# Adaptive-norm transformer block with retention heads, differential heads and an MLP

A Trainium2 kernel in raw Bass, and a series of changes to it. Each change is traced through the code, then its result is given.

The kernel streams 400 weight chunks through a four-slot `raw` ring that SP fills; ACT rounds each chunk into `w_hi`, and the vector engine subtracts to get `w_lo`. TensorE runs three products per block from the high and low parts, and `hi_ready`, `lo_ready` and `chunk_done` each count chunks in order. Before the heads, 64 ada rows in a four-slot ring are dotted with the activated conditioning vector to give shift and scale, while GPSIMD normalises token columns with `normed`. Each head phase projects the next head's q, k and v, and the gate for retention heads 5 to 7, while stage functions finish earlier heads. The output projection and the MLP groups follow, with residuals accumulated in `xy`.

## The inputs

The reference program's inputs, by name, type and shape:

~~~text
x: float32 [1, 512, 2048]
c: float32 [1, 2048]
w_ada: float32 [1, 2048, 12288]
b_ada: float32 [1, 12288]
norm1_w: float32 [1, 2048]
norm2_w: float32 [1, 2048]
w_in: float32 [1, 2048, 7168]
ret_gn_w: float32 [1, 1024]
diff_lq1: float32 [1, 64]
diff_lk1: float32 [1, 64]
diff_lq2: float32 [1, 64]
diff_lk2: float32 [1, 64]
diff_subln_w: float32 [1, 1024]
w_out: float32 [1, 2048, 2048]
w_mlp1: float32 [1, 2048, 8192]
w_mlp2: float32 [1, 8192, 2048]
final_norm_w: float32 [2048]
~~~

## The kernel

This version passes the check below. Parts that the changes do not touch are left out, as marked.

~~~python
from contextlib import ExitStack
import numpy as np
import concourse.bass as bass
from concourse import mybir
F32 = mybir.dt.float32
F32R = mybir.dt.float32r
BF16 = mybir.dt.bfloat16
ALU = mybir.AluOpType
ACT = mybir.ActivationFunctionType
AX_X = mybir.AxisListType.X
P128 = 128
D = 2048
TOK = 512
KT = D // P128
TB = TOK // P128
HD = 128
NRET = 8
NDIF = 8
DQK = HD // 2
FF = 4 * D
HALF = D // 2
NORM_EPS = 1e-6
GN_EPS = 1e-5
LAM_INIT = 0.8 - 0.6
QK_SCALE = float(DQK) ** -0.5
BIG = 3.0e38
SQUARE_TOP = 1.8446e19
MEAN_TOP = 2.658e36
LN_SCALE = 2.0 ** -64
BLOCKS = 8
CHUNK = BLOCKS * P128
NRAW = 4
NW = 2
NADA = 4
MLP_GROUPS = FF // P128 // BLOCKS
EARLY = 4
FIRST = KT
C_DIF = FIRST + 6 * EARLY + 8 * (NRET - 1 - EARLY)
C_OUT = C_DIF + 6 * NDIF
C_MLP = C_OUT + 2 * KT
PER_GROUP = 4 * BLOCKS
N_CHUNKS = C_MLP + PER_GROUP * MLP_GROUPS
A_RET = 4 * KT
N_ADA = 12 * KT
ADA_6 = (1, 1, 1, 2, 1, 2)
ADA_8 = (1,) * 8
STRIP = [0, 512, 896, 1152]
STRIPS = 1280
ROWS = [0, 128, 384, 768]
V_B1, V_B, V_N1, V_N2, V_FIN, V_HEAD = 0, 32, 96, 112, 128, 144
N_VEC = 160
class Count:
    def __init__(self, base, *terms):
        self.base, self.terms = base, terms
    def __add__(self, n):
        return Count(self.base + n, *self.terms)
    def value(self, per=1, add=0):
        total = self.base // per + add
        for factor, register in self.terms:
            assert factor % per == 0
            total = (factor // per) * register + total
        return total
    def place(self, ring):
        assert all(factor % ring == 0 for factor, _ in self.terms)
        return self.base % ring
    def above(self, n):
        return bool(self.terms) or self.base >= n
def block_kernel(nc, x_t, c, ada, weights, vecs, lams, rot, decay, ident_in, mask_in, out):
    with ExitStack() as ctx:
        def sb(name, shape, dt=F32):
            return ctx.enter_context(nc.sbuf_tensor(name, shape, dt))
        def sem(name):
            return ctx.enter_context(nc.semaphore(name))
        raw = sb("raw", [P128, NRAW, CHUNK])
        w_hi = sb("w_hi", [P128, NW, CHUNK], F32R)
        w_lo = sb("w_lo", [P128, NW, CHUNK], F32R)
        act_hi = sb("act_hi", [P128, KT, TOK], F32R)
        act_lo = sb("act_lo", [P128, KT, TOK], F32R)
        xy = sb("xy", [P128, KT, TOK])
        vec = sb("vec", [P128, N_VEC])
# ... lines 81 to 96 left out
        def pair(i):
            return scratch[:, i:i + 2, :]
        sq, hf, hm = pair(0), pair(2), pair(4)
        ssq, r_all, diag = scratch[:, 6], scratch[:, 7], scratch[:, 8]
# ... lines 101 to 105 left out
        def sbh(name, shape, dt=F32):
            return heads.enter_context(nc.sbuf_tensor(name, shape, dt))
        ada_sb = sbh("ada_sb", [P128, NADA, HALF])
        silu_c = sbh("silu_c", [P128, D])
        rot_sb = sbh("rot_sb", [P128, 2, TOK])
        decay_sb = sbh("decay_sb", [P128, TOK])
        q_t = sbh("q_t", [P128, TOK])
        k_t = sbh("k_t", [P128, TOK])
        v_t = sbh("v_t", [P128, TOK])
        v_tok = sbh("v_tok", [P128, TB, P128])
        v_sum = sbh("v_sum", [P128, TB])
        v_mean = sbh("v_mean", [P128, TB])
        strips = sbh("strips", [P128, STRIPS])
        prob = sbh("prob", [P128, 2, STRIPS])
        mask_f = sbh("mask_f", [P128, P128])
        mask = sbh("mask", [P128, P128], BF16)
        ident_b = sbh("ident_b", [P128, P128], BF16)
        top = sbh("top", [P128, 8])
        ntop = sbh("ntop", [P128, 8])
        total = sbh("total", [P128, 8])
        rtotal = sbh("rtotal", [P128, 8])
        r_first = sbh("r_first", [P128, 4])
        lam_in = sbh("lam_in", [P128, 4, DQK])
        lam_prod = sbh("lam_prod", [P128, 2, DQK])
        lam_sum = sbh("lam_sum", [P128, 2])
        lam_exp = sbh("lam_exp", [P128, 2])
        neg_lam = sbh("neg_lam", [P128, 1])
        heads.close()
        u_hi = sb("u_hi", [P128, BLOCKS, TOK], F32R)
        u_lo = sb("u_lo", [P128, BLOCKS, TOK], F32R)
        relu = sb("relu", [P128, 2, TOK])
        usq = sb("usq", [P128, 2, TOK])
        bank = [ctx.enter_context(nc.psum_tensor(f"bank{i}", [P128, TOK], F32)) for i in range(8)]
        ps_a, ps_b, ps_c, ps_d = bank[4:8]
        c_landed, vec_landed = sem("c_landed"), sem("vec_landed")
        lam_landed, ident_landed, mask_landed = sem("lam_landed"), sem("ident_landed"), sem("mask_landed")
        rot_landed, decay_landed = sem("rot_landed"), sem("decay_landed")
        raw_landed = [sem(f"raw_landed{i}") for i in range(NRAW)]
        ada_landed = [sem(f"ada_landed{i}") for i in range(NADA)]
        x_landed = [sem(f"x_landed{i}") for i in range(KT // 2)]
        hi_ready, lo_ready, chunk_done = sem("hi_ready"), sem("lo_ready"), sem("chunk_done")
        const_ready, setup_ready = sem("const_ready"), sem("setup_ready")
        silu_ready, dot_done = sem("silu_ready"), sem("dot_done")
        mod_summed, mod_ready, scale_ready = sem("mod_summed"), sem("mod_ready"), sem("scale_ready")
        modr_summed, modr_ready = sem("modr_summed"), sem("modr_ready")
        lam_dotted, lam_exped, lam_ready = sem("lam_dotted"), sem("lam_exped"), sem("lam_ready")
        sq_ready, ssq_ready = sem("sq_ready"), sem("ssq_ready")
        mean_done, tok_v_ready, tok_r_ready = sem("mean_done"), sem("tok_v_ready"), sem("tok_r_ready")
        diag_ready, spread_done, r_all_ready = sem("diag_ready"), sem("spread_done"), sem("r_all_ready")
        hf_ready, hm_ready = sem("hf_ready"), sem("hm_ready")
        act_hi_ready, act_ready = sem("act_hi_ready"), sem("act_ready")
# ... lines 157 to 172 left out
        z_ready, z_turned, tile_ready = sem("z_ready"), sem("z_turned"), sem("tile_ready")
        scaled_v, scaled_s = sem("scaled_v"), sem("scaled_s")
        out_written = sem("out_written")
        block = ctx.enter_context(nc.Block())
        @block.sync
        def _(sp):
            def load_raw(s):
                r = s.place(NRAW)
                if s.above(NRAW):
                    sp.wait_ge(lo_ready, s.value(1, 1 - NRAW))
                sp.dma_start(raw[:, r], weights[s.value()]).then_inc(raw_landed[r], 16)
            def load_ada(a):
                r = a.place(NADA)
                if a.above(NADA):
                    sp.wait_ge(dot_done, a.value(1, 1 - NADA))
                sp.dma_start(ada_sb[:, r], ada[a.value()]).then_inc(ada_landed[r], 16)
            def load_phase(h, s0, slots):
                part = 0
                for j in range(len(slots)):
                    load_raw(s0 + (j + 2))
                    for _ in range(2 * slots[j]):
                        load_ada(Count(A_RET - 16 + part, (16, h)) if not isinstance(h, int)
                                 else Count(A_RET - 16 + 16 * h + part))
                        part += 1
                    if j == 2 and (not isinstance(h, int) or h < NRET):
                        sp.wait_ge(strips_ready, h)
                        sp.dma_start(decay_sb[:], decay[h]).then_inc(decay_landed, 16)
            sp.dma_start(silu_c[:], c.partition_broadcast(P128)).then_inc(c_landed, 16)
            for p in range(KT // 2):
                sp.dma_start(xy[:, 2 * p:2 * p + 2], x_t[:, 2 * p:2 * p + 2]).then_inc(x_landed[p], 16)
            for p in range(KT // 2):
                for a in range(8 * p, 8 * p + 8):
                    load_ada(Count(a))
                    if a % 8 in (2, 5):
                        load_raw(Count(2 * p + (a % 8) // 4))
            load_raw(Count(FIRST))
            load_raw(Count(FIRST + 1))
            for h in range(1, EARLY + 1):
                load_phase(h, Count(FIRST + 6 * (h - 1)), ADA_6)
            with sp.Fori(EARLY + 1, NRET) as h:
                load_phase(h, Count(C_DIF - 8 * NRET, (8, h)), ADA_8)
            sp.wait_ge(k_ready, NRET)
            sp.dma_start(rot_sb[:, 0], rot[1, 0]).then_inc(rot_landed, 16)
            sp.dma_start(rot_sb[:, 1], rot[1, 1]).then_inc(rot_landed, 16)
            load_phase(NRET, Count(C_DIF), ADA_6)
            with sp.Fori(0, 10) as i:
                for j in range(4):
                    load_raw(Count(C_DIF + 8 + j, (4, i)))
            for s in range(C_OUT, C_OUT + 12):
                if s >= C_OUT + 4:
                    p = s - C_OUT - 4
                    sp.wait_ge(act_ready, KT + 2 * p + 2)
                    sp.dma_start(xy[:, 2 * p:2 * p + 2], x_t[:, 2 * p:2 * p + 2]).then_inc(x_landed[p], 16)
                load_raw(Count(s))
            with sp.Fori(0, (N_CHUNKS - C_OUT - 12) // 4) as i:
                for j in range(4):
                    load_raw(Count(C_OUT + 12 + j, (4, i)))
            for tb in range(TB):
                if tb < 3:
                    sp.wait_ge(scaled_v, tb + 1)
                else:
                    sp.wait_ge(scaled_s, 1)
                sp.dma_start(out[tb * P128:(tb + 1) * P128, :].rearrange("p (k f) -> p k f", f=P128),
                             xy[:, :, tb * P128:(tb + 1) * P128]).then_inc(out_written, 16)
            sp.wait_ge(out_written, 16 * TB)
        @block.tensor
        def _(pe):
            def split_products(pairs, s):
                w = s.place(NW)
                pe.wait_ge(hi_ready, s.value(1, 1))
                for i, acc, hi, lo, first, _, ready in pairs:
                    if ready is not None:
# ... lines 245 to 247 left out
                    pe.matmul(acc[:], stationary, lo, start=False, stop=False)
                pe.wait_ge(lo_ready, s.value(1, 1))
                for i, acc, hi, _, _, last, _ in pairs:
                    mm = pe.matmul(acc[:], w_lo[:, w, i * P128:(i + 1) * P128], hi, start=False, stop=last)
                mm.then_inc(chunk_done, 1)
            def tile_chunk(s, b, half):
                split_products([(i, bank[b], act_hi[:, 8 * half + i], act_lo[:, 8 * half + i],
                                 half == 0 and i == 0, half == 1 and i == BLOCKS - 1, None)
                                for i in range(BLOCKS)], s)
            def first_chunk(k):
                split_products([(i, bank[i], act_hi[:, k], act_lo[:, k], k == 0, k == KT - 1,
                                 (act_ready, k + 1) if i == 0 else None) for i in range(BLOCKS)], Count(k))
            def quad_chunk(s, j, ready0):
                split_products([(i, bank[i % 4], act_hi[:, 2 * j + i // 4], act_lo[:, 2 * j + i // 4],
                                 j == 0 and i < 4, j == 7 and i >= 4,
                                 (act_ready, ready0 + 2 * j + i // 4 + 1) if i % 4 == 0 else None)
                                for i in range(BLOCKS)], s)
            def token_scale(n):
                pe.wait_ge(ssq_ready, [KT, 2 * KT, 3 * KT][n - 1])
                for tb in range(TB):
                    mm = pe.matmul(ps_a[:, tb:tb + 1], ssq[:, tb * P128:(tb + 1) * P128], inv_d[:], start=True, stop=True)
                mm.then_inc(mean_done, 1)
                if n < 3:
                    pe.wait_ge(diag_ready, n)
                    pe.matmul(ps_b[:], ones[:], diag, start=True, stop=True).then_inc(spread_done, 1)
# ... lines 273 to 289 left out
            def dif_scores1(hp):
                pe.wait_ge(q_ready, hp + 1)
                pe.wait_ge(k_ready, hp + 1)
                pe.wait_ge(ve_ready, hp)
                dif_scores(hp, [(3, (ps_a, ps_b), 0), (2, (ps_c, ps_d), 0)], scores_done)
            def dif_scores2(hp):
                pe.wait_ge(prob_ready, hp - NRET + 1)
                dif_scores(hp, [(1, (ps_a, ps_b), 0), (0, (ps_a, ps_b), 256)], scores2_done)
            def turn_v(hp):
                pe.wait_ge(v_ready, hp + 1)
                for tb in range(TB):
                    mm = pe.transpose(ps_d[:, tb * P128:(tb + 1) * P128], v_t[:, tb * P128:(tb + 1) * P128], ident[:])
                mm.then_inc(v_turned, 1)
# ... lines 303 to 317 left out
            def head_var(hp):
                pe.wait_ge(sq_head_ready, hp + 1)
                pe.matmul(ps_c[:], inv_hd[:], sq_head, start=True, stop=True).then_inc(var_done, 1)
            ret_stage = {0: ret_scores, 1: turn_v, 2: head_out, 3: head_var}
            dif_stage = {0: dif_scores1, 1: dif_scores2, 2: turn_v, 3: turn_diff, 4: head_out, 5: head_var}
            def project(h, s0, slots, stage):
                for j in range(slots):
                    late = j == 0 and stage is ret_stage
# ... lines 326 to 362 left out
            def up_tile(g, t, q, s):
                pe.wait_ge(bank_free[t], 4 * g + 4)
                pe.wait_ge(relu_ready, 8 * g + 4 * q + t - 3)
                for half in range(2):
                    tile_chunk(s + half, t, half)
            def down_tile(g, t, q, s, first_wait):
                pe.wait_ge(bank_free[t], 4 * g + 4 + q)
                split_products([(i, bank[t], u_hi[:, i], u_lo[:, i], i == 0, i == BLOCKS - 1,
                                 (u_ready, 8 * g + i + 1) if first_wait else None) for i in range(BLOCKS)], s)
            def up_group(g, s0):
                with pe.Fori(0, 2) as q:
                    for t in range(4):
                        up_tile(g, t, q, Count(s0.base + 2 * t, *s0.terms, (8, q)))
            def down_group(g, s0):
                with pe.Fori(0, 4) as q:
                    for t in range(4):
                        down_tile(g, t, q, Count(s0.base + t, *s0.terms, (4, q)), t == 0)
# ... lines 380 to 408 left out
        def _(act):
            def round_w(s):
                r, w = s.place(NRAW), s.place(NW)
                act.wait_ge(raw_landed[r], 16 * s.value(NRAW, 1))
                if s.above(NW):
                    act.wait_ge(chunk_done, s.value(1, 1 - NW))
                nc.scalar.activation(w_hi[:, w], raw[:, r], ACT.Copy).then_inc(hi_ready, 1)
            def spread(n):
                act.wait_ge(spread_done, n)
                nc.scalar.activation(r_all, ps_b[:], ACT.Copy).then_inc(r_all_ready, 1)
            def modulated_hi(n, k, n_scale):
                act.wait_ge(scale_ready, n_scale)
                act.wait_ge(hf_ready, KT * n + k + 1)
                shift = mod1[:, k, 1:2] if n == 0 else modr[:, 1, k:k + 1]
                nc.scalar.activation(act_hi[:, k], hf[:, k % 2], ACT.Identity, bias=shift,
                                     scale=amul[:, n, k:k + 1]).then_inc(act_hi_ready, 1)
            def square_x(m, x_wait):
                act.wait_ge(*x_wait)
                if m % KT >= 2:
                    act.wait_ge(ssq_ready, m - 1)
                nc.scalar.activation(sq[:, m % 2], xy[:, m % KT], ACT.Square).then_inc(sq_ready, 1)
            def take_gate(h, source, s_end):
                act.wait_ge(chunk_done, s_end.value())
                to = xy[:, NRET + h] if isinstance(h, int) else xy[:, bass.ds(h + NRET, 1)].squeeze(1)
                nc.scalar.activation(to, source[:], ACT.Silu).then_inc(gate_ready, 1)
            def take_v(h, s_end):
                act.wait_ge(chunk_done, s_end.value())
                nc.scalar.activation(v_t[:], bank[2][:], ACT.Copy).then_inc(v_ready, 1)
            def take_v_tok(hp):
                act.wait_ge(v_turned, hp + 1)
                nc.scalar.activation(v_tok[:].rearrange("p a b -> p (a b)"), ps_d[:], ACT.Copy).then_inc(v_tok_ready, 1)
# ... lines 440 to 452 left out
            def square_o(hp):
                act.wait_ge(o_ready, hp + 1)
                nc.scalar.activation(sq_head, o_sb, ACT.Square).then_inc(sq_head_ready, 1)
# ... lines 456 to 476 left out
            def softmax1(hp):
                softmax(hp, [(3, (ps_a, ps_b), 0), (2, (ps_c, ps_d), 0)], ntop_ready, prob_ready)
            def softmax2(hp):
                softmax(hp, [(1, (ps_a, ps_b), 0), (0, (ps_a, ps_b), 256)], ntop2_ready, prob2_ready)
                second_term(hp)
            ret_stage = {1: centre_v, 2: take_o, 3: rough_root}
            dif_stage = {0: softmax1, 1: softmax2, 2: take_v_tok, 4: square_o, 5: rough_root}
            def head(h, s0, slots, stage):
                for j in range(slots):
                    round_w(s0 + (j + 1))
# ... lines 487 to 496 left out
            act.wait_ge(c_landed, 16)
            nc.scalar.activation(silu_c[:], silu_c[:], ACT.Silu).then_inc(silu_ready, 1)
            for m in range(KT):
                square_x(m, (x_landed[m // 2], 16))
# ... lines 501 to 559 left out
            def take_u(g, i, t, s_end):
                n = 8 * g + i
                act.wait_ge(chunk_done, s_end.value())
                if not isinstance(n, int) or n >= 2:
                    act.wait_ge(u_ready, n - 1)
# ... lines 565 to 567 left out
            def up_quad(g, q, s0):
                for t in range(4):
                    for half in range(2):
                        round_w(s0 + (2 * t + half + 1))
                    take_u(g, 4 * q + t, t, s0 + (2 * t + 2))
            def down_group(s0):
                with act.Fori(0, 4) as q:
                    for t in range(4):
                        round_w(Count(s0.base + t + 1, *s0.terms, (4, q)))
            for t in range(4):
                take_u(0, t, t, Count(C_MLP + 8))
# ... lines 579 to 595 left out
                                     scale=vec[:, V_FIN + m:V_FIN + m + 1]).then_inc(z_ready, 1)
            act.wait_ge(tok_r_ready, 3)
            act.wait_ge(tile_ready, KT)
            last = xy[:, :, 3 * P128:]
            nc.scalar.activation(last, last, ACT.Copy, scale=tok_r[:, 3:4]).then_inc(scaled_s, 1)
        @block.vector
        def _(dve):
            def rest_w(s):
                r, w = s.place(NRAW), s.place(NW)
                dve.wait_ge(hi_ready, s.value(1, 1))
                nc.vector.tensor_tensor(w_lo[:, w], raw[:, r], w_hi[:, w].bitcast(F32), ALU.subtract).then_inc(lo_ready, 1)
            def dot_ada(a, to):
                r = a.place(NADA)
                dve.wait_ge(ada_landed[r], 16 * a.value(NADA, 1))
                half = r % 2
                nc.vector.tensor_tensor_reduce(ada_sb[:, r], ada_sb[:, r], silu_c[:, half * HALF:(half + 1) * HALF],
                                               1.0, 0.0, ALU.mult, ALU.add, to).then_inc(dot_done, 1)
            def modulation1(p):
                for k in range(2 * p, 2 * p + 2):
                    for e in range(4):
                        dot_ada(Count(4 * k + e), part1[:, k, e // 2, e % 2:e % 2 + 1])
                ks = slice(2 * p, 2 * p + 2)
                dve.wait_ge(dot_done, 8 * p + 8)
                nc.vector.tensor_tensor(sum1[:], part1[:, ks, :, 0], part1[:, ks, :, 1], ALU.add).then_inc(mod_summed, 1)
                dve.wait_ge(mod_summed, p + 1)
                bias = vec[:, V_B1 + 4 * p:V_B1 + 4 * p + 4].rearrange("p (a b) -> p a b", b=2)
                nc.vector.tensor_tensor(mod1[:, ks], sum1[:], bias, ALU.add).then_inc(mod_ready, 1)
                dve.wait_ge(mod_ready, p + 1)
                nc.vector.scalar_tensor_tensor(amul[:, 0, ks], mod1[:, ks, 0], 1.0,
                                               vec[:, V_N1 + 2 * p:V_N1 + 2 * p + 2], ALU.add, ALU.mult)\
                    .then_inc(scale_ready, 1)
            def token_scale(n):
                dve.wait_ge(mean_done, n)
                nc.vector.tensor_scalar(tok_v[:], ps_a[:, 0:TB], NORM_EPS, None, ALU.add).then_inc(tok_v_ready, 1)
                dve.wait_ge(tok_r_ready, n)
                if n < 3:
                    nc.vector.tensor_tensor(diag.rearrange("p (a b) -> p a b", a=TB),
                                            ident[:].unsqueeze(1).broadcast_to([P128, TB, P128]),
                                            tok_r[:].unsqueeze(2).broadcast_to([P128, TB, P128]), ALU.mult)\
                        .then_inc(diag_ready, 1)
            def modulated_rest(n, k):
                dve.wait_ge(scale_ready, k // 2 + 1 if n == 0 else KT // 2 + 1)
                dve.wait_ge(hf_ready, KT * n + k + 1)
                shift = mod1[:, k, 1:2] if n == 0 else modr[:, 1, k:k + 1]
                nc.vector.tensor_scalar(hm[:, k % 2], hf[:, k % 2], amul[:, n, k:k + 1], shift, ALU.mult, ALU.add)\
                    .then_inc(hm_ready, 1)
                dve.wait_ge(hm_ready, KT * n + k + 1)
                dve.wait_ge(act_hi_ready, 2 * KT * n + k + 1)
                nc.vector.tensor_tensor(act_lo[:, k], hm[:, k % 2], act_hi[:, k].bitcast(F32), ALU.subtract)\
                    .then_inc(act_ready, 1)
            def sum_square(m):
                dve.wait_ge(sq_ready, m + 1)
                if m % KT:
                    dve.wait_ge(ssq_ready, m)
                    nc.vector.tensor_tensor(ssq, ssq, sq[:, m % 2], ALU.add).then_inc(ssq_ready, 1)
                else:
                    nc.vector.tensor_copy(ssq, sq[:, m % 2]).then_inc(ssq_ready, 1)
            def rotate(h, src, s_end, read, ready, to, dif):
                n = 2 * h + (1 if ready is k_ready else 0)
                dve.wait_ge(chunk_done, s_end.value())
                if ready is k_ready:
                    dve.wait_ge(q_ready, h + 1)
                dve.wait_ge(rot_landed, 64 if dif else 32)
                cos, sin = rot_sb[:, 0], rot_sb[:, 1]
                nc.vector.tensor_tensor(rot_a, src[:], cos, ALU.mult)
# ... lines 661 to 671 left out
            def rotate_q(h, s_end, dif):
                rotate(h, bank[0], s_end, q_read, q_ready, q_t, dif)
            def rotate_k(h, s_end, dif):
                rotate(h, bank[1], s_end, k_read, k_ready, k_t, dif)
            def decay_strips(hp):
                dve.wait_ge(scores_done, hp + 1)
                dve.wait_ge(decay_landed, 16 * hp + 16)
                for jb, (acc, at) in enumerate([(ps_a, 0), (ps_b, 0), (ps_c, 0), (ps_c, 256)]):
                    n = TOK - jb * P128
                    op = nc.vector.tensor_tensor(strips[:, STRIP[jb]:STRIP[jb] + n], acc[:, at:at + n],
                                                 decay_sb[:, 0:n], ALU.mult)
                op.then_inc(strips_ready, 1)
            def means_of_v(hp):
                dve.wait_ge(v_turned, hp + 1)
                nc.vector.reduce_sum(v_sum[:], ps_d[:].rearrange("p (a b) -> p a b", a=TB), AX_X).then_inc(v_summed, 1)
                dve.wait_ge(v_summed, hp + 1)
                nc.vector.tensor_scalar(v_mean[:], v_sum[:], -1.0 / HD, None, ALU.mult).then_inc(v_mean_ready, 1)
            def var_eps(hp):
                dve.wait_ge(var_done, hp + 1)
                nc.vector.tensor_scalar(ve, ps_c[:], GN_EPS, BIG, ALU.add, ALU.min).then_inc(ve_ready, 1)
            def finish_ret(hp):
                dve.wait_ge(rs_ready, hp + 1)
                dve.wait_ge(gate_ready, hp + 1)
                if isinstance(hp, int):
                    weight, to, gate = vec[:, V_HEAD + hp:V_HEAD + hp + 1], xy[:, hp], xy[:, NRET + hp]
                else:
                    weight = vec[:, bass.ds(hp + V_HEAD, 1)]
                    to, gate = xy[:, bass.ds(hp, 1)].squeeze(1), xy[:, bass.ds(hp + NRET, 1)].squeeze(1)
                nc.vector.scalar_tensor_tensor(y_part, o_sb, weight, rs1, ALU.mult, ALU.mult).then_inc(y_part_ready, 1)
                dve.wait_ge(y_part_ready, hp + 1)
                nc.vector.tensor_tensor(to, y_part, gate, ALU.mult).then_inc(y_ret_ready, 1)
            def clamp_o(hp):
                dve.wait_ge(o_done, hp + 1)
                nc.vector.tensor_scalar(o_sb, ps_a[:], SQUARE_TOP, -SQUARE_TOP, ALU.min, ALU.max).then_inc(o_ready, 1)
# ... lines 706 to 712 left out
            def row_tops(hp, blocks, scores, found, ready):
                dve.wait_ge(scores, hp + 1 if scores is scores_done else hp - NRET + 1)
                for ib, banks, at in blocks:
                    n = (ib + 1) * P128
# ... lines 717 to 723 left out
            def tops1(hp):
                row_tops(hp, [(3, (ps_a, ps_b), 0), (2, (ps_c, ps_d), 0)], scores_done, top_ready, ntop_ready)
            def tops2(hp):
                row_tops(hp, [(1, (ps_a, ps_b), 0), (0, (ps_a, ps_b), 256)], scores2_done, top2_ready, ntop2_ready)
# ... lines 728 to 734 left out
            def combine(hp):
                dve.wait_ge(second_ready, hp - NRET + 1)
                for ib in range(TB):
                    cols = slice(ROWS[ib], ROWS[ib] + (ib + 1) * P128)
                    op = nc.vector.scalar_tensor_tensor(prob[:, 0, cols], prob[:, 0, cols], rtotal[:, ib:ib + 1],
                                                        prob[:, 1, cols], ALU.mult, ALU.add)
                op.then_inc(diff_ready, 1)
            def diff_strips(hp):
                dve.wait_ge(diff_turned, hp - NRET + 1)
                for acc, at, n in ((ps_a, STRIP[0], 512), (ps_b, STRIP[1], 384), (ps_c, STRIP[2], 384)):
                    op = nc.vector.tensor_copy(strips[:, at:at + n], acc[:, 0:n])
                op.then_inc(strips_ready, 1)
            def modulation_rest(a, part):
                for e in range(2):
                    dot_ada(a + e, partr[:, part, e:e + 1])
            def modulation_sum(n, col):
                dve.wait_ge(dot_done, 16 * n + A_RET)
                nc.vector.tensor_tensor(sumr[:], partr[:, :, 0], partr[:, :, 1], ALU.add).then_inc(modr_summed, 1)
                dve.wait_ge(modr_summed, n)
                flat = modr[:].rearrange("p a b -> p (a b)")
                to = flat[:, bass.ds(col, 8)] if not isinstance(col, int) else flat[:, col:col + 8]
                bias = vec[:, bass.ds(col + V_B, 8)] if not isinstance(col, int) else vec[:, V_B + col:V_B + col + 8]
                nc.vector.tensor_tensor(to, sumr[:], bias, ALU.add).then_inc(modr_ready, 1)
            def head_ret(h, s0, slots, dif=False):
                part = 0
                for j in range(len(slots)):
                    rest_w(s0 + (j + 1))
                    for _ in range(slots[j]):
                        a = Count(A_RET - 16 + 16 * h + 2 * part) if isinstance(h, int) else \
                            Count(A_RET - 16 + 2 * part, (16, h))
                        modulation_rest(a, part)
                        part += 1
                    if j == 0:
                        decay_strips(h - 1)
                    if j == 1:
                        means_of_v(h - 1)
                        if not isinstance(h, int) or h > 1:
                            finish_ret(h - 2)
                    if j == 2:
                        rotate_q(h, s0 + 2, dif)
                    if j == 3:
                        var_eps(h - 1)
                    if j == 4:
                        rotate_k(h, s0 + 4, dif)
                modulation_sum(h, 8 * h - 8)
            def head_dif(h, s0):
                for j in range(6):
                    rest_w(s0 + (j + 1))
                    if j == 0:
                        tops1(h - 1)
                    if j == 1:
                        tops2(h - 1)
                        if isinstance(h, int) and h == NRET + 1:
                            finish_ret(h - 2)
                        else:
                            finish_dif(h - 2)
                        factors(h - 1)
                    if j == 2:
                        combine(h - 1)
                        rotate_q(h, s0 + 2, True)
                    if j == 3:
                        diff_strips(h - 1)
                    if j == 4:
                        clamp_o(h - 1)
                        rotate_k(h, s0 + 4, True)
                    if j == 5:
                        var_eps(h - 1)
            nc.vector.memset(ones[:], 1.0).then_inc(const_ready, 1)
            nc.vector.memset(inv_d[:], 1.0 / D).then_inc(const_ready, 1)
            nc.vector.memset(inv_hd[:], 1.0 / HD).then_inc(const_ready, 1)
            dve.wait_ge(ident_landed, 16)
            dve.wait_ge(mask_landed, 16)
            nc.vector.tensor_copy(ident_b[:], ident[:]).then_inc(const_ready, 1)
            nc.vector.tensor_copy(mask[:], mask_f[:]).then_inc(setup_ready, 1)
            for m in range(KT):
                sum_square(m)
            rest_w(Count(0))
            token_scale(1)
            dve.wait_ge(vec_landed, 16)
            dve.wait_ge(silu_ready, 1)
            modulation1(0)
            modulated_rest(0, 0)
            modulated_rest(0, 1)
            for p in range(KT // 2):
                rest_w(Count(2 * p + 1))
                if p < KT // 2 - 1:
                    modulation1(p + 1)
                rest_w(Count(2 * p + 2))
                if p < KT // 2 - 1:
                    modulated_rest(0, 2 * p + 2)
                    modulated_rest(0, 2 * p + 3)
                if p == 3:
                    dve.wait_ge(lam_landed, 16)
                    for e in range(2):
                        op = nc.vector.tensor_tensor_reduce(lam_prod[:, e], lam_in[:, 2 * e], lam_in[:, 2 * e + 1], 1.0, 0.0,
                                                            ALU.mult, ALU.add, lam_sum[:, e:e + 1])
                    op.then_inc(lam_dotted, 1)
                    dif_w = vec[:, V_HEAD + NRET:V_HEAD + NRET + NDIF]
                    nc.vector.tensor_scalar(dif_w, dif_w, 1.0 - LAM_INIT, None, ALU.mult).then_inc(setup_ready, 1)
            dve.wait_ge(lam_exped, 1)
            nc.vector.tensor_scalar(neg_lam[:], lam_exp[:, 1:2], lam_exp[:, 0:1], LAM_INIT, ALU.subtract, ALU.subtract)\
                .then_inc(lam_ready, 1)
            rotate_q(0, Count(FIRST), False)
            rotate_k(0, Count(FIRST), False)
            for h in range(1, EARLY + 1):
                head_ret(h, Count(FIRST + 6 * (h - 1)), ADA_6)
            with dve.Fori(EARLY + 1, NRET) as h:
                head_ret(h, Count(C_DIF - 8 * NRET, (8, h)), ADA_8)
            head_ret(NRET, Count(C_DIF), ADA_6, dif=True)
            dve.wait_ge(modr_ready, NRET)
            nc.vector.scalar_tensor_tensor(amul[:, 1], modr[:, 2], 1.0, vec[:, V_N2:V_N2 + KT], ALU.add, ALU.mult)\
                .then_inc(scale_ready, 1)
            head_dif(NRET + 1, Count(C_DIF + 6))
            with dve.Fori(0, 3) as i:
                for e in range(2):
                    head_dif(2 * i + (NRET + 2 + e), Count(C_DIF + 12 + 6 * e, (12, i)))
            def split_y(k):
                dve.wait_ge(act_hi_ready, KT + k + 1)
                nc.vector.tensor_tensor(act_lo[:, k], xy[:, k], act_hi[:, k].bitcast(F32), ALU.subtract).then_inc(act_ready, 1)
            split_y(0)
            split_y(1)
            hp = NRET + NDIF - 1
            for j in range(8):
                rest_w(Count(C_OUT + j + 1))
                if j == 0:
                    tops1(hp)
# ... lines 861 to 874 left out
                if j < 7:
                    split_y(2 * j + 2)
                    split_y(2 * j + 3)
            def residual(part, m, t, s_end):
                dve.wait_ge(chunk_done, s_end.value())
                if isinstance(m, int):
                    to, gate_col = xy[:, m], modr[:, part, m:m + 1]
# ... lines 882 to 884 left out
            def residual_out(m, s_end):
                dve.wait_ge(x_landed[m // 2], 32)
                residual(0, m, m % 4, s_end)
# ... lines 888 to 905 left out
            def rest_u(g, i, t):
# ... lines 907 to 910 left out
                dve.wait_ge(u_hi_ready, n + 1)
                nc.vector.tensor_tensor(u_lo[:, i], usq[:, t % 2], u_hi[:, i].bitcast(F32), ALU.subtract).then_inc(u_ready, 1)
            def up_quad(g, q, s0):
                for t in range(4):
                    for half in range(2):
                        rest_w(s0 + (2 * t + half + 1))
                    rest_u(g, 4 * q + t, t)
            def down_group(s0):
                with dve.Fori(0, 4) as q:
                    for t in range(4):
                        done = Count(s0.base + t + 1, *s0.terms, (4, q))
                        rest_w(done)
                        residual(3, 4 * q + t, t, done)
            for t in range(4):
# ... lines 925 to 935 left out
            def take_tile(m):
                dve.wait_ge(z_turned, m + 1)
                nc.vector.tensor_copy(xy[:, m], bank[4 + m % 2][:]).then_inc(tile_ready, 1)
            for m in range(KT):
                if m < KT - 1:
                    rest_w(Count(s0 + 17 + m))
                residual(3, m, m % 4, Count(s0 + 17 + m))
                if m >= 1:
# ... lines 944 to 948 left out
            for tb in range(3):
                tile = xy[:, :, tb * P128:(tb + 1) * P128]
                nc.vector.tensor_scalar(tile, tile, tok_r[:, tb:tb + 1], None, ALU.mult).then_inc(scaled_v, 1)
        @block.gpsimd
        def _(pool):
            def normed(n, k):
                pool.wait_ge(r_all_ready, n + 1)
                if KT * n + k >= 2:
                    pool.wait_ge(hm_ready, KT * n + k - 1)
                    if k >= 2:
                        pool.wait_ge(act_hi_ready, 2 * KT * n + k - 1)
                nc.gpsimd.tensor_tensor(hf[:, k % 2], xy[:, k], r_all, ALU.mult).then_inc(hf_ready, 1)
            def token_root(n):
                pool.wait_ge(tok_v_ready, n)
                nc.gpsimd.tensor_tensor(tok_r[:], tok_v[:], minus_half[:], ALU.pow).then_inc(tok_r_ready, 1)
            def refine_root(hp):
                pool.wait_ge(rs0_ready, hp + 1)
                nc.gpsimd.tensor_tensor(rs1, ve, rs0, ALU.mult).then_inc(newton, 1)
                pool.wait_ge(newton, 3 * hp + 1)
                nc.gpsimd.tensor_tensor(rs1, rs1, rs0, ALU.mult).then_inc(newton, 1)
                pool.wait_ge(newton, 3 * hp + 2)
                nc.gpsimd.tensor_scalar(rs1, rs1, -0.5, 1.5, ALU.mult, ALU.add).then_inc(newton, 1)
                pool.wait_ge(newton, 3 * hp + 3)
                nc.gpsimd.tensor_tensor(rs1, rs1, rs0, ALU.mult).then_inc(rs_ready, 1)
            nc.gpsimd.memset(ln_shift[:], 0.5 * float(np.log(LN_SCALE))).then_inc(half_ready, 1)
            nc.gpsimd.memset(minus_half[:], -0.5).then_inc(half_ready, 1)
            pool.wait_ge(half_ready, 2)
            token_root(1)
            for k in range(KT):
                normed(0, k)
            for hp in range(NRET + NDIF):
                refine_root(hp)
            token_root(2)
            for k in range(KT):
                normed(1, k)
            token_root(3)
def blocks_of(w):
    k, m = w.shape
    return w.reshape(k // P128, P128, m // P128, P128).transpose(0, 2, 1, 3)
def tile_chunks(blocks, ms):
    n_k = blocks.shape[0]
    b = blocks[:, ms].reshape(n_k // BLOCKS, BLOCKS, len(ms), P128, P128)
    return b.transpose(2, 0, 3, 1, 4).reshape(-1, P128, CHUNK)
def first_chunks(blocks, ms):
    return blocks[:, ms].transpose(0, 2, 1, 3).reshape(-1, P128, CHUNK)
def quad_chunks(blocks, ms):
    b = blocks[:, ms].reshape(8, 2, 4, P128, P128)
    return b.transpose(0, 3, 1, 2, 4).reshape(-1, P128, CHUNK)
def weight_chunks(w_in, w_out, w1, w2):
    b_in, b_out, b_up, b_down = (blocks_of(w) for w in (w_in, w_out, w1, w2))
    first = [0, NRET, 2 * NRET] + [3 * NRET + h for h in range(EARLY + 1)]
    order = [[h, NRET + h, 2 * NRET + h] + ([3 * NRET + h] if h > EARLY else []) for h in range(1, NRET)]
    order += [[4 * NRET + d, 4 * NRET + NDIF + d, 4 * NRET + 2 * NDIF + d] for d in range(NDIF)]
    parts = [first_chunks(b_in, first)] + [tile_chunks(b_in, ms) for ms in order]
    parts += [quad_chunks(b_out, [0, 1, 2, 3]), tile_chunks(b_out, list(range(4, KT)))]
    for g in range(MLP_GROUPS):
        ms = list(range(BLOCKS * g, BLOCKS * g + BLOCKS))
        parts += [quad_chunks(b_up, ms[:4]), tile_chunks(b_up, ms[4:])] if g == 0 else [tile_chunks(b_up, ms)]
        parts.append(tile_chunks(b_down[ms], list(range(KT))))
    return np.concatenate(parts)
def ada_rows(w_ada):
    cols = w_ada.T.reshape(6, KT, P128, 2, HALF).transpose(0, 1, 3, 2, 4)
    first = np.stack([cols[1], cols[0]], axis=1).reshape(-1, P128, HALF)
    rest = np.stack([cols[2], cols[3], cols[4], cols[5]]).reshape(-1, P128, HALF)
    return np.concatenate([first, rest])
def columns(v):
    return v.reshape(-1, P128).T
def packed_vectors(b_ada, norm1_w, norm2_w, final_norm_w, ret_gn_w, diff_subln_w):
    b = b_ada.reshape(6, KT, P128)
    b1 = np.stack([b[1], b[0]], axis=1).reshape(-1)
    rest = np.concatenate([b[2], b[3], b[4], b[5]]).reshape(-1)
    return np.concatenate([columns(v) for v in (b1, rest, norm1_w, norm2_w, final_norm_w, ret_gn_w, diff_subln_w)],
                          axis=1)
def rotary_tables():
# ... lines 1023 to 1027 left out
    out[0, 0] = np.tile(np.cos(ang), (2, 1))
# ... lines 1029 to 1033 left out
    for at in (0, DQK):
        out[1, 0, at:at + rot_dim] = np.tile(np.cos(ang), (2, 1))
        out[1, 1, at:at + rot_dim] = np.concatenate([-np.sin(ang), np.sin(ang)])
    return out
def decay_tables():
    lg = np.log(np.float32(1.0) - np.float32(2.0) ** (np.float32(-5.0) - np.arange(NRET, dtype=np.float32)))
    rel = np.arange(TOK)[None, :] - np.arange(P128)[:, None]
    d = np.exp(np.maximum(rel, 0)[None] * lg.astype(np.float64)[:, None, None]) * float(HD) ** -0.5
    return np.where(rel[None] >= 0, d, 0.0).astype(np.float32)
def kernel(x, c, w_ada, b_ada, norm1_w, norm2_w, w_in, ret_gn_w, diff_lq1, diff_lk1, diff_lq2, diff_lk2,
# ... lines 1044 to 1061 left out
    aps = [nc.dram_tensor(name, a.shape, mybir.dt.from_np(a.dtype), kind="ExternalInput").ap()
           for name, a in arrays.items()]
    out = nc.dram_tensor("out", (TOK, D), F32, kind="ExternalOutput").ap()
# ... lines 1065 to 1068 left out
~~~

## The check

Each version is built for the chip and then run in the instruction-level simulator with its race detector on. The run must end, and the outputs must be finite and agree with the reference within bounds. A version can fail by a data race (a PSUM bank conflict among them), a semaphore race, a deadlock, NaN or inf, wrong values, a read of memory that it has not written, or a refusal by the build. The simulator fills memory that was never written with NaN and refuses most reads of bytes that still belong to an earlier tile.

## Change 1, to the kernel above

This one passes the check and is taken as given; some later changes start from it.

~~~diff
--- before.py
+++ after.py
@@ -32,6 +32,7 @@
 NRAW = 4
 NW = 2
 NADA = 4
+NADA_1 = 6
 MLP_GROUPS = FF // P128 // BLOCKS
 EARLY = 4
 FIRST = KT
@@ -65,6 +66,10 @@
         return self.base % ring
     def above(self, n):
         return bool(self.terms) or self.base >= n
+def ada_place(a):
+    if not a.above(A_RET):
+        return a.base % NADA_1, a.base // NADA_1 + 1
+    return a.place(NADA), a.value(NADA, 1 + -(-A_RET // NADA_1) - A_RET // NADA)
 def block_kernel(nc, x_t, c, ada, weights, vecs, lams, rot, decay, ident_in, mask_in, out):
     with ExitStack() as ctx:
         def sb(name, shape, dt=F32):
@@ -117,6 +122,10 @@
         v_mean = sbh("v_mean", [P128, TB])
         strips = sbh("strips", [P128, STRIPS])
         prob = sbh("prob", [P128, 2, STRIPS])
+        def ada_at(r):
+            if r < NADA:
+                return ada_sb[:, r]
+            return prob[:].rearrange("p a b -> p (a b)")[:, (r - NADA) * HALF:(r - NADA + 1) * HALF]
         mask_f = sbh("mask_f", [P128, P128])
         mask = sbh("mask", [P128, P128], BF16)
         ident_b = sbh("ident_b", [P128, P128], BF16)
@@ -141,7 +150,7 @@
         lam_landed, ident_landed, mask_landed = sem("lam_landed"), sem("ident_landed"), sem("mask_landed")
         rot_landed, decay_landed = sem("rot_landed"), sem("decay_landed")
         raw_landed = [sem(f"raw_landed{i}") for i in range(NRAW)]
-        ada_landed = [sem(f"ada_landed{i}") for i in range(NADA)]
+        ada_landed = [sem(f"ada_landed{i}") for i in range(NADA_1)]
         x_landed = [sem(f"x_landed{i}") for i in range(KT // 2)]
         hi_ready, lo_ready, chunk_done = sem("hi_ready"), sem("lo_ready"), sem("chunk_done")
         const_ready, setup_ready = sem("const_ready"), sem("setup_ready")
@@ -758,16 +767,10 @@
             def head_ret(h, s0, slots, dif=False):
                 part = 0
                 for j in range(len(slots)):
-                    rest_w(s0 + (j + 1))
-                    for _ in range(slots[j]):
-                        a = Count(A_RET - 16 + 16 * h + 2 * part) if isinstance(h, int) else \
-                            Count(A_RET - 16 + 2 * part, (16, h))
-                        modulation_rest(a, part)
-                        part += 1
-                    if j == 0:
-                        decay_strips(h - 1)
                     if j == 1:
                         means_of_v(h - 1)
+                    rest_w(s0 + (j + 1))
+                    if j == 1:
                         if not isinstance(h, int) or h > 1:
                             finish_ret(h - 2)
                     if j == 2:
@@ -776,6 +779,13 @@
                         var_eps(h - 1)
                     if j == 4:
                         rotate_k(h, s0 + 4, dif)
+                    for _ in range(slots[j]):
+                        a = Count(A_RET - 16 + 16 * h + 2 * part) if isinstance(h, int) else \
+                            Count(A_RET - 16 + 2 * part, (16, h))
+                        modulation_rest(a, part)
+                        part += 1
+                    if j == 0:
+                        decay_strips(h - 1)
                 modulation_sum(h, 8 * h - 8)
             def head_dif(h, s0):
                 for j in range(6):
@@ -808,7 +818,6 @@
             nc.vector.tensor_copy(mask[:], mask_f[:]).then_inc(setup_ready, 1)
             for m in range(KT):
                 sum_square(m)
-            rest_w(Count(0))
             token_scale(1)
             dve.wait_ge(vec_landed, 16)
             dve.wait_ge(silu_ready, 1)
@@ -816,11 +825,8 @@
             modulated_rest(0, 0)
             modulated_rest(0, 1)
             for p in range(KT // 2):
-                rest_w(Count(2 * p + 1))
                 if p < KT // 2 - 1:
                     modulation1(p + 1)
-                rest_w(Count(2 * p + 2))
-                if p < KT // 2 - 1:
                     modulated_rest(0, 2 * p + 2)
                     modulated_rest(0, 2 * p + 3)
                 if p == 3:
@@ -836,6 +842,8 @@
                 .then_inc(lam_ready, 1)
             rotate_q(0, Count(FIRST), False)
             rotate_k(0, Count(FIRST), False)
+            dve.wait_ge(lo_ready, FIRST)
+            rest_w(Count(FIRST))
             for h in range(1, EARLY + 1):
                 head_ret(h, Count(FIRST + 6 * (h - 1)), ADA_6)
             with dve.Fori(EARLY + 1, NRET) as h:
@@ -958,6 +966,10 @@
                     if k >= 2:
                         pool.wait_ge(act_hi_ready, 2 * KT * n + k - 1)
                 nc.gpsimd.tensor_tensor(hf[:, k % 2], xy[:, k], r_all, ALU.mult).then_inc(hf_ready, 1)
+            def rest_w(s):
+                pool.wait_ge(hi_ready, s + 1)
+                nc.gpsimd.tensor_tensor(w_lo[:, s % NW], raw[:, s % NRAW], w_hi[:, s % NW].bitcast(F32), ALU.subtract)\
+                    .then_inc(lo_ready, 1)
             def token_root(n):
                 pool.wait_ge(tok_v_ready, n)
                 nc.gpsimd.tensor_tensor(tok_r[:], tok_v[:], minus_half[:], ALU.pow).then_inc(tok_r_ready, 1)
@@ -973,9 +985,16 @@
             nc.gpsimd.memset(ln_shift[:], 0.5 * float(np.log(LN_SCALE))).then_inc(half_ready, 1)
             nc.gpsimd.memset(minus_half[:], -0.5).then_inc(half_ready, 1)
             pool.wait_ge(half_ready, 2)
+            rest_w(0)
             token_root(1)
-            for k in range(KT):
-                normed(0, k)
+            normed(0, 0)
+            normed(0, 1)
+            for p in range(KT // 2):
+                rest_w(2 * p + 1)
+                if p < KT // 2 - 1:
+                    normed(0, 2 * p + 2)
+                    normed(0, 2 * p + 3)
+                    rest_w(2 * p + 2)
             for hp in range(NRET + NDIF):
                 refine_root(hp)
             token_root(2)
~~~

## Change 2, on top of change 1

~~~diff
--- before.py
+++ after.py
@@ -122,10 +122,6 @@
         v_mean = sbh("v_mean", [P128, TB])
         strips = sbh("strips", [P128, STRIPS])
         prob = sbh("prob", [P128, 2, STRIPS])
-        def ada_at(r):
-            if r < NADA:
-                return ada_sb[:, r]
-            return prob[:].rearrange("p a b -> p (a b)")[:, (r - NADA) * HALF:(r - NADA + 1) * HALF]
         mask_f = sbh("mask_f", [P128, P128])
         mask = sbh("mask", [P128, P128], BF16)
         ident_b = sbh("ident_b", [P128, P128], BF16)
@@ -150,7 +146,7 @@
         lam_landed, ident_landed, mask_landed = sem("lam_landed"), sem("ident_landed"), sem("mask_landed")
         rot_landed, decay_landed = sem("rot_landed"), sem("decay_landed")
         raw_landed = [sem(f"raw_landed{i}") for i in range(NRAW)]
-        ada_landed = [sem(f"ada_landed{i}") for i in range(NADA_1)]
+        ada_landed = [sem(f"ada_landed{i}") for i in range(NADA)]
         x_landed = [sem(f"x_landed{i}") for i in range(KT // 2)]
         hi_ready, lo_ready, chunk_done = sem("hi_ready"), sem("lo_ready"), sem("chunk_done")
         const_ready, setup_ready = sem("const_ready"), sem("setup_ready")
@@ -767,10 +763,16 @@
             def head_ret(h, s0, slots, dif=False):
                 part = 0
                 for j in range(len(slots)):
+                    rest_w(s0 + (j + 1))
+                    for _ in range(slots[j]):
+                        a = Count(A_RET - 16 + 16 * h + 2 * part) if isinstance(h, int) else \
+                            Count(A_RET - 16 + 2 * part, (16, h))
+                        modulation_rest(a, part)
+                        part += 1
+                    if j == 0:
+                        decay_strips(h - 1)
                     if j == 1:
                         means_of_v(h - 1)
-                    rest_w(s0 + (j + 1))
-                    if j == 1:
                         if not isinstance(h, int) or h > 1:
                             finish_ret(h - 2)
                     if j == 2:
@@ -779,13 +781,6 @@
                         var_eps(h - 1)
                     if j == 4:
                         rotate_k(h, s0 + 4, dif)
-                    for _ in range(slots[j]):
-                        a = Count(A_RET - 16 + 16 * h + 2 * part) if isinstance(h, int) else \
-                            Count(A_RET - 16 + 2 * part, (16, h))
-                        modulation_rest(a, part)
-                        part += 1
-                    if j == 0:
-                        decay_strips(h - 1)
                 modulation_sum(h, 8 * h - 8)
             def head_dif(h, s0):
                 for j in range(6):
~~~

This change restores the earlier order of work in `head_ret`, removes `ada_at`, and sizes `ada_landed` by `NADA` again, while the early `w_lo` subtractions stay on GPSIMD. Two things are to be checked: whether every index into `ada_landed` stays below `NADA` with no caller of `ada_at` left, and whether `head_ret`'s restored order finds `lo_ready` at the count that its chunks assume.

`load_ada` and `dot_ada`, in the version it starts from, both compute `r = a.place(NADA)` and name `ada_sb[:, r]` directly. `place` returns `self.base % ring`, so r runs from 0 to 3; the loop term's factor of 16 satisfies its assert. Row a is load a // 4 + 1 of its slot, which is what `16 * a.value(NADA, 1)` waits for. Four semaphores therefore cover every index, and neither function goes through `ada_at`.

GPSIMD's `rest_w` runs for chunks 0 to 15 and leaves `lo_ready` at 16. The vector engine then executes `dve.wait_ge(lo_ready, FIRST)` and `rest_w(Count(FIRST))`, which makes 17. The restored body is the one in the kernel above, where the loop over p had also left 17 by this point. `head_ret(1, ...)` opens with chunk 17: `round_w` waits there for `chunk_done` at 16, which `rotate_q(0, Count(FIRST), False)` has already seen. Six slots split s0 + 1 to s0 + 6, so the next phase again finds chunk s0 split and the count at s0 + 1.

Verdict: it passes the check.

Result: the version passed the check.

## Change 3, to the kernel above

~~~diff
--- before.py
+++ after.py
@@ -836,6 +836,8 @@
                 .then_inc(lam_ready, 1)
             rotate_q(0, Count(FIRST), False)
             rotate_k(0, Count(FIRST), False)
+            dve.wait_ge(lo_ready, FIRST)
+            rest_w(Count(FIRST))
             for h in range(1, EARLY + 1):
                 head_ret(h, Count(FIRST + 6 * (h - 1)), ADA_6)
             with dve.Fori(EARLY + 1, NRET) as h:
~~~

This change adds, on the vector engine after `rotate_k(0, ...)`, a wait for `lo_ready` to reach `FIRST` and a call of `rest_w(Count(FIRST))`. Two things are to be checked: whether each chunk adds exactly one to `lo_ready`, as the waits in `split_products` and `load_raw` assume, and whether the `raw` and `w_lo` slots that this call touches are free of conflicting accesses when it runs.

The vector engine calls `rest_w(Count(0))` and then, for p = 0 to 7, `rest_w(Count(2 * p + 1))` and `rest_w(Count(2 * p + 2))`. The last of these is chunk 16, which is `FIRST`, so the loop leaves `lo_ready` at 17. The added wait for 16 is already met, and the added call splits chunk 16 again: that chunk gives two increments.

The added call reads `raw` slot 16 % 4 = 0 and waits only for `hi_ready` at 17, which covers the five loads of that slot up to chunk 16. SP issues the sixth load, chunk 20, at j = 2 of `load_phase(1, ...)`, behind a wait for `lo_ready` at 20 - 3 = 17. The first split of chunk 16 meets it, and the four ada loads ahead of it need no more than the 64 dots of `modulation1`. Nothing orders this DMA against the second read, so they race on `raw`. The call also rewrites `w_lo` slot 0 with no wait on chunk 16's products, a second hazard in the same instruction.

Verdict: it fails with a data race.

Result: the version failed with a data race.

~~~text
RaceCondition: Single-core race (core 0)
READ(raw) without proper synchronization with prior op WRITE(raw) that updates raw_landed0 to 96, but this READ only waited on raw_landed0 >= 80. The prior op is SDMA packets on HWDGE queue of SP (qSPDynamicHW) engines 0,1,2,3,4,5,6,7,8,9,10,11,12,13,14,15 (#97 on engine 0).
Prior Instruction I-230 :  SP DMACopy wait:S[lo_ready]>=17 out=[dt.float32@raw_set:[[4096, 128], [1, 1024]]] in=[dt.float32@weights_set+2621440:[[1024, 128], [1, 1024]]] queue=qSPDynamicHW mode=Copy oob_is_err=True cce_op=AluOpType.bypass single_packet=False ant_dge_precooked=True  update:S[raw_landed0]+=16
[cut]
~~~

## Change 4, on top of change 1

~~~diff
--- before.py
+++ after.py
@@ -191,10 +191,11 @@
                     sp.wait_ge(lo_ready, s.value(1, 1 - NRAW))
                 sp.dma_start(raw[:, r], weights[s.value()]).then_inc(raw_landed[r], 16)
             def load_ada(a):
-                r = a.place(NADA)
-                if a.above(NADA):
-                    sp.wait_ge(dot_done, a.value(1, 1 - NADA))
-                sp.dma_start(ada_sb[:, r], ada[a.value()]).then_inc(ada_landed[r], 16)
+                r = ada_place(a)[0]
+                ring = NADA if a.above(A_RET) else NADA_1
+                if a.above(ring):
+                    sp.wait_ge(dot_done, a.value(1, 1 - ring))
+                sp.dma_start(ada_at(r), ada[a.value()]).then_inc(ada_landed[r], 16)
             def load_phase(h, s0, slots):
                 part = 0
                 for j in range(len(slots)):
@@ -614,10 +615,10 @@
                 dve.wait_ge(hi_ready, s.value(1, 1))
                 nc.vector.tensor_tensor(w_lo[:, w], raw[:, r], w_hi[:, w].bitcast(F32), ALU.subtract).then_inc(lo_ready, 1)
             def dot_ada(a, to):
-                r = a.place(NADA)
-                dve.wait_ge(ada_landed[r], 16 * a.value(NADA, 1))
-                half = r % 2
-                nc.vector.tensor_tensor_reduce(ada_sb[:, r], ada_sb[:, r], silu_c[:, half * HALF:(half + 1) * HALF],
+                r, landed = ada_place(a)
+                dve.wait_ge(ada_landed[r], 16 * landed)
+                half = a.base % 2
+                nc.vector.tensor_tensor_reduce(ada_at(r), ada_at(r), silu_c[:, half * HALF:(half + 1) * HALF],
                                                1.0, 0.0, ALU.mult, ALU.add, to).then_inc(dot_done, 1)
             def modulation1(p):
                 for k in range(2 * p, 2 * p + 2):
~~~

This change makes `load_ada` and `dot_ada` use a ring of `NADA_1` slots for rows below `A_RET`, with the two extra slots inside `prob`, and `NADA` slots after that. Two things are to be checked: whether the `dot_done` waits and `ada_landed` counts stay right for each slot across `A_RET`, and whether `prob` has no other use while it holds ada rows.

Rows 0 to 63 take slot a % 6 and count a // 6 + 1. Slots 0 to 3 receive eleven rows each, ending with rows 60 to 63; slots 4 and 5 receive ten, ending with 58 and 59. From row 64 `ada_place` gives a % 4 and a // 4 + 1 + 11 - 16, so row 64 is load 12 of slot 0. Below `A_RET`, `load_ada` waits for `dot_done` at a - 5, the dot of row a - 6. From there it waits at a - 3: row 64 waits for 61, the dot of row 60, its slot's previous occupant, and rows 65 to 67 wait for rows 61 to 63. `ada_rows` alternates the two halves row by row and the loop factor 16 is even, so `a.base % 2` picks the right half of `silu_c`.

The extra slots cover 2048 of the 2560 columns of `prob`. Their last dots run in `modulation1(7)`, which waits for `dot_done` at 64, before `head_ret(1, ...)`. `combine` and the softmax stages belong to differential heads; `softmax1` takes `ntop_ready`, which `tops1` supplies from `head_dif` on, later on the vector engine's in-order queue than those dots.

Verdict: it passes the check.

Result: the version passed the check.
